# A change to a kernel

A Trainium2 kernel in raw Bass. Each change is traced through the code before it is run; then its result is given, and at the end why.

## The inputs

From the reference program:

~~~python
D_MODEL = 1024
BATCH = 1
SEQ = 256
DEPTH = 1
DEC_BATCH = 8
DEC_SEQ = 8
PAST_LEN = 1024
PAGE_SIZE = 128
SWA_HEADS = 8
SWA_KV_HEADS = 2
SWA_HEAD_DIM = 64
SWA_GROUP = SWA_HEADS // SWA_KV_HEADS
WINDOW = 128
SWA_BLOCK = 128
ATTN_SCALE = SWA_HEAD_DIM ** -0.5
GLA_HEADS = 4
GLA_DK = 64
GLA_DV = 128
GLA_GATE_RANK = 16
GLA_GATE_NORM = 16.0
GLA_CHUNK = 16
GLA_SCALE = GLA_DK ** -0.5
A_WIDTH = SWA_HEADS * SWA_HEAD_DIM
KV_WIDTH = SWA_KV_HEADS * SWA_HEAD_DIM
GLA_K_WIDTH = GLA_HEADS * GLA_DK
B_WIDTH = GLA_HEADS * GLA_DV
IN_SPLITS = (A_WIDTH, KV_WIDTH, KV_WIDTH, GLA_K_WIDTH, GLA_K_WIDTH, B_WIDTH, GLA_GATE_RANK, B_WIDTH, D_MODEL, D_MODEL)
IN_WIDTH = sum(IN_SPLITS)
N_EXPERTS = 32
TOP_K = 4
D_FF = D_MODEL
SWIGLU_ALPHA = 1.702
SWIGLU_LIMIT = 7.0
MOE_BLOCK = 128
NORM_EPS = 1e-5
QK_EPS = 1e-6
NEG_INF = -1e30
kernel_name = "hybrid_swa_sink_gla_moe_step"
_drawn_inputs = setup_inputs
def setup_inputs(seed: int = 0) -> dict:
    key = jax.random.key(seed)
    ks = jax.random.split(key, 32)
    def nrm(k, shape, scale):
        return jax.random.normal(k, shape, jnp.float32) * scale
    win = min(WINDOW, PAST_LEN)
    return {
        "x_prompt": nrm(ks[0], (BATCH, SEQ, D_MODEL), 1.0),
        "x_sample": nrm(ks[1], (DEC_BATCH, DEC_SEQ, D_MODEL), 1.0),
        "cache_swa_k": nrm(ks[2], (DEPTH, DEC_BATCH, win, SWA_KV_HEADS, SWA_HEAD_DIM), 1.0),
        "cache_swa_v": nrm(ks[3], (DEPTH, DEC_BATCH, win, SWA_KV_HEADS, SWA_HEAD_DIM), 1.0),
        "state_gla": nrm(ks[4], (DEPTH, DEC_BATCH, GLA_HEADS, GLA_DK, GLA_DV), 1.0),
        "norm1": 1.0 + nrm(ks[5], (DEPTH, D_MODEL), 0.01),
        "w_in": nrm(ks[6], (DEPTH, D_MODEL, IN_WIDTH), D_MODEL ** -0.5),
        "q_norm": 1.0 + nrm(ks[7], (DEPTH, SWA_HEAD_DIM), 0.01),
        "k_norm": 1.0 + nrm(ks[8], (DEPTH, SWA_HEAD_DIM), 0.01),
        "sinks": nrm(ks[9], (DEPTH, SWA_HEADS), 0.5),
        "w_gk": nrm(ks[10], (DEPTH, GLA_GATE_RANK, GLA_K_WIDTH), GLA_GATE_RANK ** -0.5),
        "b_gk": nrm(ks[11], (DEPTH, GLA_K_WIDTH), 0.01),
        "gla_norm": 1.0 + nrm(ks[12], (DEPTH, GLA_DV), 0.01),
        "w_a": nrm(ks[13], (DEPTH, A_WIDTH, D_MODEL), A_WIDTH ** -0.5),
        "w_b": nrm(ks[14], (DEPTH, B_WIDTH, D_MODEL), B_WIDTH ** -0.5),
        "w_o": nrm(ks[15], (DEPTH, D_MODEL, D_MODEL), D_MODEL ** -0.5),
        "norm2": 1.0 + nrm(ks[16], (DEPTH, D_MODEL), 0.01),
        "w_router": nrm(ks[17], (DEPTH, D_MODEL, N_EXPERTS), D_MODEL ** -0.5),
        "b_router": nrm(ks[18], (DEPTH, N_EXPERTS), 0.01),
        "w1": nrm(ks[19], (DEPTH, N_EXPERTS, D_MODEL, 2 * D_FF), D_MODEL ** -0.5),
        "b1": nrm(ks[20], (DEPTH, N_EXPERTS, 2 * D_FF), 0.01),
        "w2": nrm(ks[21], (DEPTH, N_EXPERTS, D_FF, D_MODEL), D_FF ** -0.5),
        "b2": nrm(ks[22], (DEPTH, N_EXPERTS, D_MODEL), 0.01),
    }
def setup_inputs(seed=0):
    import zlib
    import numpy as np
    out = dict(_drawn_inputs(seed))
    spreads = {}
    factors = {'q_norm': 7.651,
     'k_norm': 5.986,
     'sinks': 35.031,
     'b_gk': 13.007,
     'b1': 8.0,
     'b2': 8.0,
     'gla_norm': 2.897}
    for name, (base, spread) in spreads.items():
        noise = np.random.default_rng([zlib.crc32(name.encode()), seed]).standard_normal(out[name].shape)
        drawn = base * np.exp(spread * noise) if base else spread * noise
        out[name] = __import__('jax').numpy.asarray(drawn.astype(out[name].dtype))
    for name, factor in factors.items():
        out[name] = (out[name] * factor).astype(out[name].dtype)
    return out
~~~

## The kernel

This version passes the check below. Parts that the changes do not touch are left out, as marked.

~~~python
from contextlib import ExitStack
import numpy as np
import concourse.bass as bass
from concourse import mybir
F32 = mybir.dt.float32
I32 = mybir.dt.int32
U32 = mybir.dt.uint32
ALU = mybir.AluOpType
ACT = mybir.ActivationFunctionType
AX = mybir.AxisListType
P = 128
D = 1024
KD = D // P
PROMPT, NSEQ, TSEQ = 256, 8, 8
T = PROMPT + NSEQ * TSEQ
TILES = [(0, 128), (128, 128), (256, 64)]
# ... lines 17 to 24 left out
EXPERTS, TOPK, FF = 32, 4, 1024
SLOTS = 64
PASSES = T // SLOTS
KF = FF // P
NORM_EPS, QK_EPS, NEG = 1e-5, 1e-6, -1e30
SCALE = 0.125
# ... lines 31 to 55 left out
def unit_done(m):
    last = [("va", 2), ("q", 3), ("q", 3), ("qb", 1), ("kb", 1), ("vb", 2), ("vb", 2)]
    return tiles_done(*last[m]) if m < len(last) else FIRST_RB + 2 * (m - 6)
# ... lines 59 to 79 left out
NCONST = _at
def constants():
    c = {n: np.zeros((P, w), np.float32) for n, (_, w) in CONST_AT.items()}
# ... lines 83 to 111 left out
def layer(nc: bass.Bass, x_prompt, x_sample, cache_k, cache_v, state_gla, norm1, w_in, q_norm, k_norm,
          sinks, w_gk, b_gk, gla_norm, w_a, w_b, w_o, norm2, w_router, b_router, w1, b1, w2, b2, consts,
          y_prompt, y_sample, k_prompt, v_prompt, s_prompt, k_sample, v_sample, s_sample):
    with ExitStack() as ctx:
        def sb(name, shape, dt=F32):
            return ctx.enter_context(nc.sbuf_tensor(name, shape, dt))
        def sem(name):
            return ctx.enter_context(nc.semaphore(name))
        ring = sb("ring", [P, RING, 2048])
        cst = sb("cst", [P, NCONST])
        acc = sb("acc", [P, 3, D])
        region2 = sb("region2", [P, 3 * D])
        xnT = sb("xnT", [P, KD, T])
# ... lines 125 to 140 left out
        w_glow = ring[:, 18, 1280:1536].rearrange("p (k c) -> p k c", k=KD)
        wgk = ring[:, 18, 1536:1792]
        b1T = sb("b1T", [P, EXPERTS, 2, KF])
# ... lines 144 to 152 left out
        sel = sb("sel", [P, 3, EXPERTS])
        gates = sb("gates", [P, 3, EXPERTS + 2])
        place = sb("place", [P, 3, EXPERTS + 2])
        most = sb("most", [1, 1], I32)
        def const(name, rows_=P):
            a, w = CONST_AT[name]
            return cst[0:rows_, a:a + w]
# ... lines 160 to 178 left out
        scratch = acc[:, :, :].rearrange("p t c -> p (t c)")
# ... lines 180 to 189 left out
        squares_o = xnT[:, 0:4, :]
        rstd_o = xnT[:, 4:8, :]
# ... lines 192 to 195 left out
        moe2 = xnT[:, :, :].rearrange("p a b -> p (a b)")
        y_sb = moe2[:, 0:D]
        b2r = [tile[0:EXPERTS, 2, 512:D] for tile in (acc, hn)]
        early = moe2[:, 0:2048]
        hT = moe2[:, 1024:2048].rearrange("p (s f t) -> p s f t", s=2, f=KF)
        glu = moe2[:, 2048:2560].rearrange("p (f t) -> p f t", f=KF)
        lin = moe[:, 2048:2560].rearrange("p (f t) -> p f t", f=KF)
        sig_flat = sb("sig", [P, KF * SLOTS])[:, :]
        sig = sig_flat.rearrange("p (f t) -> p f t", f=KF)
        masks = cst[:, CONST_AT["band"][0]:CONST_AT["slot"][0]]
# ... lines 206 to 219 left out
        ps = ctx.enter_context(nc.psum_tensor("ps", [P, 8, 512], F32))
        NB, XB, YB, VB_, WB = 3, 4, 5, 6, 7
        x_in = [sem(f"x_in{t}") for t in range(3)]
        ident_in, consts_in, rows_in, small_in, cache_in = (sem(n) for n in (
            "ident_in", "consts_in", "rows_in", "small_in", "cache_in"))
        b1_in, b1_turned, norm1_in = sem("b1_in"), sem("b1_turned"), sem("norm1_in")
        unit_in = [sem(f"unit_in{m}") for m in range(STREAM_SLOTS)]
        wa_in, wb_in, wo_in, s0_in = (sem(n) for n in ("wa_in", "wb_in", "wo_in", "s0_in"))
        x_again = [sem(f"x_again{t}") for t in range(3)]
# ... lines 229 to 234 stand in the diff
        xy_ready, xy_freed = sem("xy_ready"), sem("xy_freed")
        vw_ready, vw_freed = sem("vw_ready"), sem("vw_freed")
        gates_ready = sem("gates_ready")
        lsp_ready, decay_ready, exps_ready, gla_ops = (sem(n) for n in ("lsp_ready", "decay_ready", "exps_ready", "gla_ops"))
        max_ready, exp_done, p_ready = sem("max_ready"), sem("exp_done"), sem("p_ready")
        pads_ready, sqo_ready, varo_ready, rstdo_ready, ob_done = (sem(n) for n in (
            "pads_ready", "sqo_ready", "varo_ready", "rstdo_ready", "ob_done"))
        merged_ready, mg_ready, mg_freed = (sem(n) for n in ("merged_ready", "mg_ready", "mg_freed"))
        h_psum, h_ready, ss2_ready, base2_ready, rstd2_ready, hn_ready, hnT_psum, hnT_ready, lg_psum = (sem(n) for n in (
            "h_psum", "h_ready", "ss2_ready", "base2_ready", "rstd2_ready", "hn_ready", "hnT_psum", "hnT_ready", "lg_psum"))
        top_ready, gexp_ready, route_ready, pos_psum, gT_copied, sel_ready, gT_psum = (sem(n) for n in (
            "top_ready", "gexp_ready", "route_ready", "pos_psum", "gT_copied", "sel_ready", "gT_psum"))
        lgt_freed, lgp_psum, lgp_copied, twin_psum, rt_scaled, placed_freed = (sem(n) for n in (
            "lgt_freed", "lgp_psum", "lgp_copied", "twin_psum", "rt_scaled", "placed_freed"))
        act_steps, dve_steps = sem("act_steps"), sem("dve_steps")
        b2_in, n2_in = sem("b2_in"), sem("n2_in")
        states_out, y_out = sem("states_out"), sem("y_out")
        stores, count_ready, slots_moved = sem("stores"), sem("count_ready"), sem("slots_moved")
        chunk_in = [[sem(f"chunk_in{m}{h}") for h in range(2)] for m in range(ROOMS)]
        w1_in = [sem(f"w1_in{k}") for k in range(KD)]
        w2_last = [sem(f"w2_last{j}") for j in range(4)]
        w2_in = [sem(f"w2_in{j}") for j in range(4)]
        w1_used, w2_used = sem("w1_used"), sem("w2_used")
        early_in, ahead_in = sem("early_in"), sem("ahead_in")
        pick_ready, gpick_ready, gather_done, xe_ready, gpT_done, gpT_copied = (sem(n) for n in (
            "pick_ready", "gpick_ready", "gather_done", "xe_ready", "gpT_done", "gpT_copied"))
        u_copied, ut_done, glu_biased, glu_ready, lin_biased, lin_ready, sig_ready, prod_ready, h_act = (sem(n) for n in (
            "u_copied", "ut_done", "glu_biased", "glu_ready", "lin_biased", "lin_ready", "sig_ready", "prod_ready", "h_act"))
        y_copied, comb_done, comb_added = (sem(n) for n in ("y_copied", "comb_done", "comb_added"))
        y_half_copied, half_done, half_added = (sem(n) for n in ("y_half_copied", "half_done", "half_added"))
# ... lines 265 to 279 left out
        def x_tile(t):
            return x_sample.rearrange("b t c -> (b t) c") if t == 2 else x_prompt[0, t * P:(t + 1) * P, :]
        def x_half(tokens, half):
            return tokens.rearrange("b t c -> (b t) c")[:, 512 * half:512 * half + 512]
        def order_of(f):
            return f // 4 * 4 + f % 2 * 2 + f // 2 % 2
        block = ctx.enter_context(nc.Block())
        @block.sync
# ... lines 288 to 295 stand in the diff
                             ).then_inc(unit_in[m % STREAM_SLOTS], 16)
            for m in range(STREAM_SLOTS):
                load_unit(m)
                if m == 3:
                    sp.dma_start(cst[:, 2 * P:NCONST], consts[:, 2 * P:NCONST]).then_inc(consts_in, 16)
            for m in range(STREAM_SLOTS, NU):
# ... lines 302 to 318 left out
            for t in range(2):
                sp.dma_start(acc[:, t, :], x_tile(t)).then_inc(x_again[t], 16)
            for half in range(2):
                sp.dma_start(acc[64 * half:64 * half + 64, 2, 0:512], x_half(x_sample, half)
# ... lines 323 to 393 left out
            def store_half(t, half):
                if t < 2:
                    sp.dma_start(y_prompt[0, t * P:(t + 1) * P, 512 * half:512 * half + 512],
                                 acc[:, t, 512 * half:512 * half + 512]).then_inc(y_out, 16)
                else:
                    sp.dma_start(x_half(y_sample, half), acc[64 * half:64 * half + 64, 2, 0:512]).then_inc(y_out, 16)
# ... lines 400 to 402 left out
            with sp.If(busiest > SLOTS):
# ... lines 404 to 410 left out
                sp.wait_ge(comb_added, 3 * (HALF * PASSES + 1))
                sp.nop()
            for t in range(3):
                sp.wait_ge(half_added, t + 1)
                store_half(t, 0)
            for t in range(3):
                sp.wait_ge(comb_added, 3 * HALF + t + 1)
                store_half(t, 1)
            sp.wait_ge(stores, 16 * 20)
# ... lines 420 to 436 stand in the diff
            pool.dma_start(n2_cols[:, :].rearrange("p (h k) -> p h k", h=2),
                           norm2[0].rearrange("(h p k) -> p h k", h=2, p=P)).then_inc(n2_in, 16)
            pool.dma_start(w_glow[:, :, 0:RANK], w_in[0, :, C_GLOW:C_RB].rearrange("(k p) c -> p k c", p=P)).then_inc(small_in, 16)
            for q in range(4):
                pool.dma_start(wgk[32 * q:32 * q + RANK, :], w_gk[0]).then_inc(small_in, 16)
            pool.dma_start(sinkc[:, :], sinks.partition_broadcast(P).rearrange("p a h -> p (a h)")).then_inc(small_in, 16)
# ... lines 443 to 464 left out
            pool.dma_start(s_sample[0].rearrange("b (j a) k v -> (a k) (b j) v", a=2),
                           S_new.rearrange("p b j v -> p (b j) v")).then_inc(states_out, 16)
            for half in range(2):
                pool.dma_start(b2r[half], b2[0, :, 512 * half:512 * half + 512]).then_inc(b2_in, 16)
        @block.tensor
        def _(pe):
# ... lines 471 to 476 stand in the diff
            for t, (t0, r) in enumerate(TILES):
                pe.wait_ge(x_in[t], 16)
                for k in (0, 1, 2, 4, 5, 6, 7, 3):
# ... lines 480 to 485 stand in the diff
                          start=True, stop=True, skip_group_check=True).then_inc(row_psum, 1)
            def vectors_to_columns():
                pe.wait_ge(rows_in, 16 * 5)
                take(N_USES, n_freed, "vectors")
                pe.transpose(ps[:, NB, 0:13], rows[:, :], ident[0:13, 0:13]).then_inc(n_ready, 1)
            unit_at = [0]
            def need_unit(m):
                if m >= unit_at[0]:
                    pe.wait_ge(unit_in[m % STREAM_SLOTS], 16 * (m // STREAM_SLOTS + 1))
                    unit_at[0] = m + 1
            def project(n):
# ... lines 497 to 500 left out
                if kind in ("va", "vb"):
                    t0, r = TILES[j]
                    if kind == "va":
                        for k in range(KD):
                            mm = pe.matmul(ps[0:r, bank, 0:P], xnT[:, k, t0:t0 + r], unit(0)[:, k, P:2 * P],
                                           start=(k == 0), stop=(k == KD - 1))
                    else:
                        for c in range(2):
                            need_unit(5 + c)
                        if j < 2:
                            for c in range(2):
                                for k in range(KD):
                                    mm = pe.matmul(ps[:, bank, UNIT * c:UNIT * c + UNIT], xnT[:, k, t0:t0 + r],
                                                   unit(5 + c)[:, k, :], start=(k == 0), stop=(k == KD - 1))
                        else:
                            for k in range(KD):
                                for c in range(2):
                                    mm = pe.matmul(ps[64 * c:64 * c + 64, bank, 0:UNIT], xnT[:, k, t0:t0 + r],
# ... lines 519 to 521 left out
                if kind == "glow":
                    pe.wait_ge(small_in, 16 * 8)
                    pe.wait_ge(consts_in, 16)
                    for step in range(2):
                        for q in range(4):
                            mm = pe.matmul(ps[32 * q:32 * q + 32, bank, 0:T], w_glow[:, 4 * step + q, :],
                                           xnT[:, 4 * step + q, :], start=(step == 0), stop=(step == 1))
                    mm.then_inc(pj_ready, 1)
                    return
                if kind == "q":
                    for m in (1, 2):
                        need_unit(m)
                    for k in range(KD):
                        for g in range(KVH):
                            mm = pe.matmul(ps[HD * g:HD * g + HD, bank, 0:T], unit(1 + g)[:, k, HD * j:HD * j + HD],
                                           xnT[:, k, :], start=(k == 0), stop=(k == KD - 1))
# ... lines 538 to 542 left out
                for k in range(KD):
                    if n == 0:
                        pe.wait_ge(xnT_ready, k + 1)
                    mm = pe.matmul(ps[:, bank, 0:T], unit(m)[:, k, c:c + P], xnT[:, k, :],
# ... lines 547 to 553 left out
            def gate_logits():
                take(XY_USES, xy_freed, "z")
                pe.wait_ge(pj_freed, tiles_done("glow", 0))
                for j in range(PAIRS):
                    mm = pe.matmul(ps[:, XB + j, 0:T], wgk[:, P * j:P * j + P], glT[:, :], start=True, stop=True)
# ... lines 559 to 604 left out
            def attend(s):
# ... lines 606 to 608 left out
                if s < 4:
                    blocks = [1] if s < 2 else [0, 1]
                    for kb in blocks:
                        for g in range(KVH):
                            mm = pe.matmul(outs[g][:, 0:256], vA[:, s // 2 - 1 + kb, HD * g:HD * g + HD],
                                           pT[:, kb, 2 * g:2 * g + 2, :].rearrange("p h q -> p (h q)"),
                                           start=(kb == blocks[0]), stop=(kb == 1), skip_group_check=True)
                else:
                    for hf in range(2):
                        for g in range(KVH):
                            pe.matmul(outs[g][:, P * hf:P * hf + P], vA[0:64, 2, HD * g:HD * g + HD], pT[0:64, 1, 2 * g + hf, :],
                                      start=True, stop=False, skip_group_check=True)
                        for q in range(4):
                            for g in range(KVH):
                                mm = pe.matmul(outs[g][:, P * hf + 32 * q:P * hf + 32 * q + 32],
                                               cv[:, 4 * hf + q, HD * g:HD * g + HD],
                                               pT[:, 0, 2 * g + hf, 32 * q:32 * q + 32],
                                               start=False, stop=(q == 3), skip_group_check=True)
                mm.then_inc(n_ready, 1)
            def decays(name, tiles):
                take(XY_USES, xy_freed, name)
                pe.wait_ge(gla_ops, 1)
                for t in tiles:
                    t0, r = TILES[t]
# ... lines 633 to 638 left out
            def turn_keys(t):
                take(N_USES, n_freed, f"gkeys{t}")
                pe.wait_ge(gla_ops, 1)
                t0, r = TILES[t]
# ... lines 643 to 645 left out
            def state_steps(which):
                take(XY_USES, xy_freed, f"state{which}")
                pe.wait_ge(n_freed, use(N_USES, f"gkeys{min(which, 2)}"))
                t = min(which, 2)
                for j in range(PAIRS):
                    for c in (0, 2, 1, 3):
                        rows_ = 64 if which < 2 else 32
                        row = rows_ * (c // 2)
                        keys = kB[:, t, c % 2, :] if which < 2 else kMs[:, 2 * (which - 2) + c % 2, :]
# ... lines 655 to 660 left out
            def gla_out(sample):
                take(VW_USES, vw_freed, "gla_s" if sample else "gla_p")
                pe.wait_ge(xy_freed, use(XY_USES, "state1"))
                if sample:
                    pe.wait_ge(pads_ready, 6)
                    pe.wait_ge(s0_in, 16)
                for j in range(PAIRS):
                    bank = ps[:, VB_ + j, 0:2 * (T - PROMPT if sample else PROMPT)].rearrange("p (a q) -> p a q", a=2)
                    if sample:
                        for a in range(2):
                            pe.matmul(bank[:, a, :], vB[:, 2, P * (2 * j + a):P * (2 * j + a) + P], AT_s[:, a, j, :],
                                      start=(a == 0), stop=False, skip_group_check=True)
                        for b in range(NSEQ):
                            s0 = TSEQ * b
                            mm = pe.matmul(bank[:, :, s0:s0 + TSEQ], S0[:, b, j, :],
                                           q_pair[:, :, j, PROMPT + s0:PROMPT + s0 + TSEQ],
                                           start=False, stop=(b == NSEQ - 1), skip_group_check=True)
                    else:
                        for a in range(2):
                            for t in range(2):
                                pe.matmul(bank[:, a, P * t:P * t + P], vB[:, t, P * (2 * j + a):P * (2 * j + a) + P],
                                          AT_p[:, a, t, j, :], start=(a == t == 0), stop=False, skip_group_check=True)
                        for c in range(1, NCH):
                            s0 = CHUNK * c
                            mm = pe.matmul(bank[:, :, s0:s0 + CHUNK], S_all[:, c, j, :], q_pair[:, :, j, s0:s0 + CHUNK],
                                           start=False, stop=(c == NCH - 1), skip_group_check=True)
# ... lines 687 to 722 left out
            def branch(w_sb, operand, m, u):
# ... lines 724 to 727 left out
                for k in range(4):
                    mm = pe.matmul(ps[:, u % 3, 0:T], w_sb[:, k, P * m:P * m + P], operand[:, k, :],
# ... lines 730 to 741 left out
            def project_h(t, c, ks, last=False):
                t0, r = TILES[t]
                for k in ks:
                    if t < 2:
                        mm = pe.matmul(ps[:, (XB, VB_)[t] + c, :], xnT[:, k, t0:t0 + r], wo_sb[c][:, k, :],
                                       start=(k == 0), stop=(k == KD - 1), skip_group_check=True)
                    else:
                        for half in range(2):
                            mm = pe.matmul(ps[64 * half:64 * half + 64, 1, :], xnT[:, k, t0:t0 + r], wo_sb[half][:, k, :],
                                           start=(k == 0), stop=(k == KD - 1), skip_group_check=True)
                if last:
                    mm.then_inc(h_psum, 1)
            def turn_h(t, part=0):
# ... lines 755 to 768 left out
                for bank, k in blocks:
                    mm = pe.transpose(ps[:, bank, P * (k % 4):P * (k % 4) + P], acc[:, t, P * k:P * k + P], ident)
                mm.then_inc(hnT_psum, 1)
            def logit_parts(t, steps=(0, 1)):
                t0, r = TILES[t]
# ... lines 774 to 779 left out
                else:
                    pe.wait_ge(hnT_ready, 4 if steps[-1] else 2)
                for step in steps:
                    for a in range(4):
                        k = 4 * step + a
                        mm = pe.matmul(ps[32 * a:32 * a + 32, (2, 6, 2)[t], 0:r], w_rt[:, k, :], hnT[:, k, t0:t0 + r],
                                       start=(step == 0), stop=(step == 1), skip_group_check=True)
                if steps[-1]:
# ... lines 788 to 793 left out
            def places(t, parts):
# ... lines 795 to 798 left out
                for s in parts:
                    pe.wait_ge(sel_ready, ROUTED.index(s) + 1)
                    rr = TILES[s][1]
                    before = const("before_s" if t == 2 else "before")
                    mm = pe.matmul(ps[:, NB, 0:EXPERTS],
                                   (before if s == t else const("ones"))[0:rr, :], sel[0:rr, s, :],
                                   start=(s == 2), stop=(s == t), skip_group_check=True)
# ... lines 806 to 811 left out
            def pick_part(half, t, last):
                for k in range(4):
                    at = 512 * half + P * k
                    mm = pe.matmul(ps[:, XB + half, P * k:P * k + P], hn[:, t, at:at + P], pick[:, t, :],
                                   start=False, stop=last and k == 3, skip_group_check=True)
                return mm
            def pick_sample():
                for k in range(4):
                    for half in range(2):
                        rows_ = slice(64 * half, 64 * half + 64)
                        pe.matmul(ps[:, XB + half, P * k:P * k + P], hn[rows_, 2, P * k:P * k + P], pick[rows_, 2, :],
                                  start=(k == 0), stop=False, skip_group_check=True)
# ... lines 824 to 836 left out
            pe.wait_ge(pads_ready, 6)
            pe.wait_ge(mg_freed, 2 * KD)
            project_h(2, 0, range(KD), last=True)
# ... lines 840 to 851 left out
            project_h(1, 0, range(2, KD), last=True)
# ... lines 853 to 856 left out
            project_h(0, 1, range(4, KD), last=True)
# ... lines 858 to 863 left out
            project_h(1, 1, range(5, KD), last=True)
# ... lines 865 to 874 left out
            def count_tokens():
                for t, (_, r) in enumerate(TILES):
                    mm = pe.matmul(ps[0:1, NB, 96:128], const("ones")[0:r, 0:1], sel[0:r, t, :],
                                   start=(t == 0), stop=(t == 2))
                mm.then_inc(pos_psum, 1)
            def turn_dense_gates():
                pe.wait_ge(route_ready, 1)
                pe.wait_ge(lgt_freed, 3)
                for t, (t0, r) in enumerate(TILES):
                    mm = pe.transpose(ps[0:EXPERTS, 6, t0:t0 + r], gates[0:r, t, 0:EXPERTS], ident[0:r, 0:r])
                mm.then_inc(gT_psum, 1)
            def gather(p, added):
                pe.wait_ge(pick_ready, p + 3)
                if added is not None:
                    pe.wait_ge(comb_added, added)
# ... lines 890 to 893 left out
            def up(n, which, again=None, first=False):
                if not first:
                    pe.wait_ge(u_copied, n)
                for k in range(KD):
                    if first and k == 4:
                        count_tokens()
                    if which == 0 and k % 4 == 0:
                        pe.wait_ge(xe_ready, n + 1 + k // 4)
                    if again is None:
                        i = CHUNK_AT["w1", n, k // 4]
                        slot = ROOM_ORDER[i % ROOMS] + k % 4
                        if i in (0, ROOMS) and k % 4 < 2:
                            if k % 4 == 0:
                                pe.wait_ge(ahead_in if i else early_in, 16)
                            else:
                                pe.wait_ge(chunk_in[0][0], 16 * LANDED[i, 0])
                        elif k % 2 == 0 and (i, k % 4 // 2) in LANDED:
                            pe.wait_ge(chunk_in[i % ROOMS][k % 4 // 2], 16 * LANDED[i, k % 4 // 2])
                    else:
                        slot = k
                        pe.wait_ge(w1_in[k], 16 * again + 16)
                    weights = early if again is None and n == k == 0 else ring[:, slot, :]
                    columns = weights.rearrange("p (j q x) -> p q j x", q=4, x=4)
                    for q in range(4):
                        o = 64 * (q % 2)
                        mm = pe.matmul(ps[o:o + 64, q // 2, :].rearrange("p (j x) -> p j x", x=4),
                                       xeT[:, k, SLOTS * which:SLOTS * (which + 1)], columns[:, q],
                                       start=(k == 0), stop=(k == KD - 1))
                    mm.then_inc(w1_used, 1)
            def turn(n, first=False):
                pe.wait_ge(u_copied, n + 1)
# ... lines 925 to 934 left out
            def down_end(c, part, loads=None):
                main, j = loads is None, 2 * c + part
                slot = ROOM_ORDER[CHUNK_AT["w2", EXPERTS - 1, 0] % ROOMS] + j if main else j
                pe.wait_ge(w2_last[j], 16 if main else 16 * loads + 16)
                for f in range(4 * part, 4 * part + 4):
                    for a in range(2):
                        at = 512 * (f % 4) + 256 * a
                        mm = pe.matmul(ps[64 * a:64 * a + 64, 7 - c, 0:256], hT[:, 1, order_of(f), :],
                                       ring[:, slot, at:at + 256], start=(f == 0), stop=(f == KF - 1), skip_group_check=True)
                mm.then_inc(w2_used, 1)
            def combine_end(p, c):
                for t, (t0, r) in enumerate(TILES):
# ... lines 947 to 957 stand in the diff
                        if f % 4 == 0 and (i, f // 4) in LANDED:
                            pe.wait_ge(chunk_in[i % ROOMS][f // 4], 16 * LANDED[i, f // 4])
                    elif last:
                        slot = f // 2
                        if f % 2 == 0:
                            pe.wait_ge(w2_last[f // 2], 16 * loads)
                    else:
                        slot = 8 + f // 2
                        if f % 2 == 0:
                            pe.wait_ge(w2_in[f // 2], 16 * loads)
                    for c in range(2):
                        mm = pe.matmul(ps[64 * c:64 * c + 64, 6, :], hT[:, which, order_of(f), :],
                                       ring[:, slot, D * (f % 2) + 512 * c:D * (f % 2) + 512 * c + 512],
                                       start=(f == 0), stop=(f == KF - 1))
                    if f % 2:
                        mm.then_inc(w2_used, 1)
            def turn_gates(p):
                pe.wait_ge(gpick_ready, p + 1)
                pe.wait_ge(xe_ready, 2 * p + 2)
                for t, (t0, r) in enumerate(TILES):
# ... lines 978 to 984 left out
            def add_biases(t, bank):
                if t == 1:
                    pe.wait_ge(comb_added, 1)
                else:
                    pe.wait_ge(b2_in, 32)
                t0, r = TILES[t]
                spread(bank, t, gateT[:, t0:t0 + r], b2r)
            def combine(c, t, bank):
                if bank == XB:
                    pe.wait_ge(comb_added, c)
                t0, r = TILES[t]
                spread(bank, t, gpickT[:, t0:t0 + r], [y_sb[:, 0:512], y_sb[:, 512:D]])
            def body(p, again=None, loads=None, first=False):
                main = again is None
                fresh = first and main
                if first and not main:
                    gather(p, 3 * p + 3)
                up(2 * p, 0, again, first=fresh)
                if not first:
                    down(2 * p - 1, 1, loads)
                elif main:
# ... lines 1006 to 1011 left out
                elif main:
                    pe.wait_ge(gT_copied, 1)
                    add_biases(0, XB)
                up(2 * p + 1, 1, None if main else again + 1)
                if not first:
                    combine(3 * p + 1, 1, XB)
                elif main:
# ... lines 1019 to 1022 left out
                elif main:
                    add_biases(2, 2)
                down(2 * p, 0, None if main else loads + 1, first=fresh)
                pe.wait_ge(comb_added, 3 * p + 3)
                turn(2 * p + 1)
                turn_gates(p)
                gather(p + 1, 3 * p + 3)
# ... lines 1030 to 1049 stand in the diff
                pe.wait_ge(lin_biased, 2 * p + 2)
                down_end(0, 0, b)
# ... lines 1052 to 1060 stand in the diff
            for p in range(HALF - 1):
                body(p, first=p == 0)
            last_body(HALF - 1)
            pe.wait_ge(count_ready, 1)
            busiest = pe.value_load(most[0:1, 0:1], min_val=0, max_val=T)
            with pe.If(busiest > SLOTS):
# ... lines 1067 to 1072 left out
            pe.nop()
        @block.scalar
        def _(act):
            steps = [0]
            def link(ins):
                steps[0] += 1
# ... lines 1079 to 1084 stand in the diff
                r = TILES[t][1]
                act.wait_ge(x_in[t], 16)
                nc.scalar.activation(x_sq[0:r, t, :], acc[0:r, t, :], ACT.Square,
                                     accum_out=small[0:r, t:t + 1]).then_inc(ss_ready, 1)
            def root_x(t):
                r = TILES[t][1]
# ... lines 1091 to 1098 left out
            def evacuate(n):
# ... lines 1100 to 1108 left out
                elif kind in ("va", "vb"):
                    r = TILES[j][1]
# ... lines 1111 to 1213 left out
            def squares_h(t, a, b, into, nth):
                act.wait_ge(h_ready, nth)
                nc.scalar.activation(hn[:, t, a:b], acc[:, t, a:b], ACT.Square,
                                     accum_out=small[:, into:into + 1]).then_inc(ss2_ready, 1)
            def root_h(t):
# ... lines 1219 to 1222 left out
                for half in range(2 if t < 2 else 1):
                    at = slice(512 * half, 512 * half + 512)
                    out = nc.scalar.activation(hn[:, t, at].rearrange("p (k q) -> p q k", q=P),
                                               acc[:, t, at].rearrange("p (q k) -> p q k", k=4), ACT.Copy,
# ... lines 1227 to 1258 left out
            def copy_u(n, first=False):
# ... lines 1260 to 1262 left out
                nc.scalar.copy(u_sb[:, :, :], ps[:, 0:2, :]).then_inc(u_copied, 1)
# ... lines 1264 to 1268 left out
            def copy_y(n, which, combined):
                act.wait_ge(w2_used, 4 * n + 4)
                act.wait_ge(comb_done, combined)
                rows_ = slice(SLOTS * which, SLOTS * which + SLOTS)
                nc.scalar.copy(y_sb[rows_, 0:512], ps[0:64, 6, :])
                nc.scalar.copy(y_sb[rows_, 512:D], ps[64:128, 6, :]).then_inc(y_copied, 1)
# ... lines 1275 to 1286 left out
            def body(p, first=False, main=False):
                copy_u(2 * p, first=first and main)
                if not first:
                    copy_y(2 * p - 1, 1, 3 * p)
                elif main:
                    act.wait_ge(gT_psum, 1)
                    nc.scalar.copy(gateT[:, :], ps[0:EXPERTS, 6, 0:T]).then_inc(gT_copied, 1)
                gate_sigmoid(2 * p, first=first and main)
                copy_u(2 * p + 1)
                copy_y(2 * p, 0, 3 * p + 3)
                copy_gates(p)
# ... lines 1298 to 1305 stand in the diff
                copy_y(2 * p, 0, 3 * p + 3)
                copy_y_end(2 * p + 1, 3 * p + 3)
            HALF = EXPERTS // 2
            body(0, first=True, main=True)
            for i in range(1, HALF - 1):
                body(i)
# ... lines 1312 to 1322 left out
        @block.vector
        def _(dve):
            steps = [0]
            def link(ins):
                steps[0] += 1
                ins.then_inc(dve_steps, 1)
# ... lines 1329 to 1334 stand in the diff
            def mean_x(t):
                r = TILES[t][1]
                dve.wait_ge(ss_ready, t + 1)
                link(dve.tensor_scalar(small[0:r, 4 + t:5 + t], small[0:r, t:t + 1], 1.0 / D, NORM_EPS, ALU.mult, ALU.add))
                dve.reciprocal(small[0:r, 4 + t:5 + t], small[0:r, 4 + t:5 + t]).then_inc(inv_ms_ready, 1)
            def take_row(t):
                t0, r = TILES[t]
# ... lines 1342 to 1349 left out
            for k in range(KD):
                dve.scalar_tensor_tensor(xnT[:, k, :], ps[:, k, 0:T], cols[:, k:k + 1], rstd_row, ALU.mult, ALU.mult
# ... lines 1352 to 1385 left out
            for j in range(PAIRS):
                last = dve.tensor_scalar(zb[:, j, :], ps[:, XB + j, 0:T], cols[:, 16 + j:17 + j], None, ALU.add)
            last.then_inc(xy_freed, 1)
# ... lines 1389 to 1394 left out
            for first, end, c in ((0, PROMPT, CHUNK), (PROMPT, T, TSEQ)):
                b4 = B[:, :, first:end].rearrange("p j (n c) -> p j n c", c=c)
                shape = [P, PAIRS, (end - first) // c, c]
                for dst, at in ((D1, c // 2 - 1), (D2, c - 1)):
                    last = dve.tensor_tensor(dst[:, :, first:end].rearrange("p j (n c) -> p j n c", c=c), b4,
                                             wide(b4[:, :, :, at:at + 1], shape), ALU.subtract)
            last.then_inc(decay_ready, 1)
# ... lines 1402 to 1404 left out
            def softmax_max(s):
# ... lines 1406 to 1408 left out
                for g in range(KVH):
                    bank = ps[:, XB + g, :]
                    if s < 4:
                        w = 256 if s >= 2 else P
                        out = S_at[:, 512 * g:512 * g + 512].rearrange("p (h c) -> p h c", h=2)[:, :, 256 - w:256]
                        last = dve.scalar_tensor_tensor(
                            out, bank.rearrange("p (h c) -> p h c", h=2)[:, :, 0:w], SCALE,
                            wide(const("band")[:, 256 - w:256].unsqueeze(1), [P, 2, w]), ALU.mult, ALU.add)
                    else:
                        last = dve.scalar_tensor_tensor(S_at[:, 384 * g:384 * g + 384], bank[:, 0:384], SCALE,
                                                        const("sample_mask"), ALU.mult, ALU.add)
                last.then_inc(xy_freed, 1)
# ... lines 1421 to 1448 left out
            def mask_decays_prompt():
                dve.wait_ge(xy_ready, use(XY_USES, "decays_p"))
                for a in range(2):
                    last = dve.tensor_tensor(AT_p[:, a, :, :, :].rearrange("p t j s -> p (t j) s"),
                                             ps[:, XB + a, :].rearrange("p (c s) -> p c s", c=4),
                                             wide(const("gla_mask").unsqueeze(1), [P, 4, P]), ALU.mult)
                last.then_inc(xy_freed, 1)
            def mask_decays_sample():
                dve.memset(AT_s[64:128, :, :, :], 0.0)
                dve.wait_ge(xy_ready, use(XY_USES, "decays_s"))
                for a in range(2):
                    last = dve.tensor_tensor(AT_s[0:64, a, :, :],
                                             ps[0:64, XB + a, 0:P].rearrange("p (c s) -> p c s", c=2),
                                             wide(const("gla_smask", 64).unsqueeze(1), [64, 2, 64]), ALU.mult)
                last.then_inc(xy_freed, 1)
# ... lines 1464 to 1471 left out
            def step_states(which):
                dve.wait_ge(xy_ready, use(XY_USES, f"state{which}"))
                if which == 2:
                    dve.wait_ge(s0_in, 16)
                for c in range(4):
                    for j in range(PAIRS):
                        update = ps[:, XB + c // 2, 256 * (c % 2) + P * j:256 * (c % 2) + P * j + P]
                        if which < 2:
                            n = 4 * which + c
                            if n == 0:
                                last = dve.tensor_copy(S_all[:, 1, j, :], update)
                            else:
                                last = dve.scalar_tensor_tensor(S_all[:, n + 1, j, :], S_all[:, n, j, :],
                                                                dec[:, j, n:n + 1], update, ALU.mult, ALU.add)
                        else:
                            b = 4 * (c // 2) + 2 * (which - 2) + c % 2
                            last = dve.scalar_tensor_tensor(S_new[:, b, j, :], S0[:, b, j, :],
                                                            dec[:, j, NCH + b:NCH + b + 1], update, ALU.mult, ALU.add)
                    if which < 2 and c < 3:
                        link(last)
                last.then_inc(xy_freed, 1)
                if which == 0:
# ... lines 1494 to 1547 left out
            for m in range(KD):
# ... lines 1549 to 1552 left out
                dve.tensor_tensor(xnT[:, m, :], gaT[:, m, :], gbT[:, m, :], ALU.add).then_inc(merged_ready, 1)
            def add_h(t, a, b, nth):
                bank = (XB, VB_ + a // 512, 1)[t]
                dve.wait_ge(h_psum, nth)
                dve.tensor_tensor(acc[:, t, a:b], acc[:, t, a:b],
                                  ps[:, bank:bank + (b - a) // 512, :].rearrange("p a b -> p (a b)"), ALU.add
                                  ).then_inc(h_ready, 1)
            def turned_h(t):
                t0 = TILES[t][0]
# ... lines 1562 to 1581 left out
            def choose(t):
# ... lines 1583 to 1593 left out
                dve.tensor_reduce(sel[:, t, :], onehot[t].rearrange("p k e -> p e k"), AX.X, ALU.add
                                  ).then_inc(sel_ready, 1)
                dve.tensor_scalar(top_neg[t], top8[t][:, 0:1], -1.0, None, ALU.mult).then_inc(top_ready, 1)
            def placed(t):
# ... lines 1598 to 1600 left out
                dve.scalar_tensor_tensor(place[:, t, 0:EXPERTS], ps[:, NB, 0:EXPERTS], 1.0, sel[:, t, :],
                                         ALU.add, ALU.mult).then_inc(placed_freed, 1)
                dve.wait_ge(placed_freed, nth)
                dve.tensor_tensor(pick[:, t, :].rearrange("p (e s) -> p e s", e=2), slots_of(2),
                                  wide(place[:, t, 0:2].unsqueeze(2), [P, 2, SLOTS]), ALU.is_equal).then_inc(pick_ready, 1)
            def slots_of(n):
                return wide(const("slot").unsqueeze(1), [P, n, SLOTS])
            def weigh():
# ... lines 1609 to 1615 left out
                for t in range(3):
                    last = dve.tensor_reduce(gates[:, t, 0:EXPERTS], onehot_g[t].rearrange("p k e -> p e k"), AX.X, ALU.add)
                last.then_inc(route_ready, 1)
# ... lines 1619 to 1627 left out
            dve.wait_ge(pads_ready, 6)
# ... lines 1629 to 1648 left out
            def count():
# ... lines 1650 to 1652 left out
            def pick_tokens(p, e):
                dve.wait_ge(gather_done, 2 * p)
                for t in range(3):
                    last = dve.tensor_tensor(pick[:, t, :].rearrange("p (e s) -> p e s", e=2), slots_of(2),
                                             wide(place[:, t, bass.ds(e, 2)].unsqueeze(2), [P, 2, SLOTS]), ALU.is_equal)
                last.then_inc(pick_ready, 1)
            def pick_gates(p, e, fresh=False):
                if not fresh:
                    dve.wait_ge(gpT_done, p)
                for which in range(2):
                    for t, (_, r) in enumerate(TILES):
                        last = dve.tensor_scalar(gpick[0:r, t, SLOTS * which:SLOTS * (which + 1)],
                                                 const("slot", r),
                                                 place[0:r, t, bass.ds(e + which, 1)],
                                                 gates[0:r, t, bass.ds(e + which, 1)], ALU.is_equal, ALU.mult)
                last.then_inc(gpick_ready, 1)
# ... lines 1669 to 1678 left out
            def swiglu(n, e, which, fresh=False):
# ... lines 1680 to 1682 left out
                dve.tensor_tensor(glu, ps[:, 2, :].rearrange("p (f t) -> p f t", f=KF),
                                  wide(b1T[:, bass.ds(e, 1), 0, :].rearrange("p a f -> p (a f)").unsqueeze(2), [P, KF, SLOTS]),
# ... lines 1685 to 1687 left out
                dve.tensor_tensor(lin, ps[:, 3, :].rearrange("p (f t) -> p f t", f=KF),
                                  wide(b1T[:, bass.ds(e, 1), 1, :].rearrange("p a f -> p (a f)").unsqueeze(2), [P, KF, SLOTS]),
# ... lines 1690 to 1698 left out
                dve.tensor_tensor(hT[:, which, :, :], lin, sig, ALU.mult).then_inc(h_act, 1)
            def add(c, t, bank=XB):
                dve.wait_ge(comb_done, c + 1)
                if t < 2:
                    dve.tensor_tensor(acc[:, t, :], acc[:, t, :],
                                      ps[:, bank:bank + 2, :].rearrange("p a b -> p (a b)"), ALU.add).then_inc(comb_added, 1)
                else:
                    dve.tensor_tensor(acc[:, t, 0:512], acc[:, t, 0:512], ps[:, bank, :], ALU.add).then_inc(comb_added, 1)
            def body(p, i, first=False, main=False, last=False):
                fresh = first and main
                if first:
                    take_tokens(p, fresh)
                if fresh:
                    weigh()
                    count()
                pick_gates(p, 2 * i, fresh)
                if not last:
                    pick_tokens(p + 1, 2 * i + 2)
                swiglu(2 * p, 2 * i, 0, fresh)
                if not first or main:
                    for t in range(3):
                        add(3 * p + t, t, (XB, 0 if last else XB, 2)[t])
# ... lines 1721 to 1723 left out
            def tail(p, c0):
                for c in range(2):
                    for t in range(3):
# ... lines 1727 to 1734 left out
                        dve.tensor_tensor(into, into, bank, ALU.add).then_inc(comb_added if c else half_added, 1)
# ... lines 1736 to 1771 left out
~~~

## The check

Each version is built for the chip and then run in the instruction-level simulator with its race detector on. The run must end, and the outputs must be finite and agree with the reference within bounds. A version can fail by a data race, a semaphore race, a deadlock, NaN or inf, wrong values, a read of memory that it has not written, or a refusal by the build. The simulator fills memory that was never written with NaN and refuses most reads of bytes that still belong to an earlier tile.

## Change 1, to the kernel above

~~~diff
--- before.py
+++ after.py
@@ -229,6 +229,7 @@
         ss_ready, inv_ms_ready, rstd_ready = (sem(n) for n in ("ss_ready", "inv_ms_ready", "rstd_ready"))
         xnT_ready = sem("xnT_ready")
         root_warm, row_psum, row_copied = sem("root_warm"), sem("row_psum"), sem("row_copied")
+        blank_ready = sem("blank_ready")
         pj_ready, pj_freed = sem("pj_ready"), sem("pj_freed")
         sq_ready, var_ready, qk_rstd, qk_done = (sem(n) for n in ("sq_ready", "var_ready", "qk_rstd", "qk_done"))
         n_ready, n_freed = sem("n_ready"), sem("n_freed")
@@ -288,8 +289,7 @@
         def _(sp):
             sp.dma_start(acc[:, 0, :], x_tile(0)).then_inc(x_in[0], 16)
             sp.dma_start(cst[:, 0:2 * P], consts[:, 0:2 * P]).then_inc(ident_in, 16)
-            for t in (1, 2):
-                sp.dma_start(acc[0:TILES[t][1], t, :], x_tile(t)).then_inc(x_in[t], 16)
+            sp.wait_ge(x_in[0], 16)
             def load_unit(m):
                 c = W_UNITS[m]
                 sp.dma_start(unit(m), w_in[0, :, c:c + UNIT].rearrange("(k p) c -> p k c", p=P)
@@ -420,17 +420,18 @@
             sp.wait_ge(y_out, 16 * 6)
         @block.gpsimd
         def _(pool):
+            pool.memset(place[:, :, :], 0.0).then_inc(pads_ready, 1)
+            pool.memset(gates[:, :, :], 0.0).then_inc(pads_ready, 1)
+            pool.memset(sel[:, :, :], 0.0).then_inc(pads_ready, 1)
+            pool.memset(w_glow[:, :, :], 0.0).then_inc(pads_ready, 1)
+            pool.memset(wgk[:, :], 0.0).then_inc(pads_ready, 1)
+            pool.wait_ge(x_in[1], 16)
             pool.dma_start(rows[0:8, :], norm2.rearrange("l (k p) -> (l k) p", p=P)).then_inc(rows_in, 16)
             for at, vector in ((10, q_norm), (11, k_norm)):
                 pool.dma_start(rows[at:at + 1, :].rearrange("p (g d) -> p g d", g=KVH),
                                vector.unsqueeze(1).broadcast_to([1, KVH, HD])).then_inc(rows_in, 16)
             pool.dma_start(rows[8:10, :], b_gk.rearrange("l (k p) -> (l k) p", p=P)).then_inc(rows_in, 16)
             pool.dma_start(rows[12:13, :], gla_norm).then_inc(rows_in, 16)
-            pool.memset(place[:, :, :], 0.0).then_inc(pads_ready, 1)
-            pool.memset(gates[:, :, :], 0.0).then_inc(pads_ready, 1)
-            pool.memset(sel[:, :, :], 0.0).then_inc(pads_ready, 1)
-            pool.memset(w_glow[:, :, :], 0.0).then_inc(pads_ready, 1)
-            pool.memset(wgk[:, :], 0.0).then_inc(pads_ready, 1)
             pool.wait_ge(pads_ready, 5)
             pool.memset(vB[64:128, 2, :], 0.0).then_inc(pads_ready, 1)
             pool.wait_ge(unit_in[2], 16)
@@ -471,6 +472,11 @@
             def take(uses, freed, name):
                 if use(uses, name) > 1:
                     pe.wait_ge(freed, use(uses, name) - 1)
+            def spin(operand, count):
+                for _ in range(count):
+                    pe.matmul(ps[:, 2, T:512], operand[:, 0:P], operand, start=True, stop=True, skip_group_check=True)
+            pe.wait_ge(blank_ready, 1)
+            spin(xnT[:, 0, 0:192], 6)
             pe.wait_ge(ident_in, 16)
             pe.wait_ge(norm1_in, 16)
             pe.transpose(ps[:, NB, T:T + 8], norm1_row[:, :], ident[0:8, 0:8]).then_inc(n_ready, 1)
@@ -480,6 +486,8 @@
                     if k == 3 and t == 0:
                         pe.wait_ge(n_freed, use(N_USES, "n1_column"))
                     pe.transpose(ps[:, k, t0:t0 + r], acc[0:r, t, P * k:P * k + P], ident[0:r, 0:r])
+                if t < 2:
+                    spin(cst[:, 0:192], 2 - t)
             for t, (_, r) in enumerate(TILES):
                 pe.wait_ge(rstd_ready, t + 1)
                 pe.matmul(ps[:, 7 - t, T:T + r], small[0:r, 8 + t:9 + t].broadcast_to([r, P]), ident[0:r, 0:r],
@@ -947,11 +955,11 @@
                     out = ps[:, (0, XB)[c] + t, :] if t < 2 else ps[64 * c:64 * c + 64, 2 + c, :]
                     pe.matmul(out, gpickT[:, t0:t0 + r], y_sb[:, 512 * c:512 * c + 512], start=True, stop=True
                               ).then_inc(comb_done if c else half_done, 1)
-            def down(n, which, loads=None, first=False, last=False):
+            def down(n, which, loads=None, first=False, last=False, steps=range(KF)):
                 pe.wait_ge(h_act, n + 1)
                 if not first:
                     pe.wait_ge(y_copied, n)
-                for f in range(KF):
+                for f in steps:
                     if loads is None:
                         i = CHUNK_AT["w2", n, 0]
                         slot = ROOM_ORDER[i % ROOMS] + f // 2
@@ -1030,20 +1038,21 @@
             def last_body(p, again=None, loads=None, b=None):
                 main = again is None
                 up(2 * p, 0, again)
+                down(2 * p - 1, 1, loads)
                 turn(2 * p)
-                down(2 * p - 1, 1, loads)
                 pe.wait_ge(y_copied, 2 * p)
                 pe.wait_ge(gpT_copied, p)
-                pe.wait_ge(u_copied, 2 * p + 1)
                 combine(3 * p, 0, XB)
                 combine(3 * p + 1, 1, 0)
                 pe.wait_ge(lin_biased, 2 * p + 1)
                 combine(3 * p + 2, 2, 2)
                 turn_gates(p)
+                pe.wait_ge(comb_added, 3 * p + 2)
+                up(2 * p + 1, 1, None if main else again + 1)
+                down(2 * p, 0, None if main else loads + 1, steps=range(2))
                 pe.wait_ge(comb_added, 3 * p + 3)
-                up(2 * p + 1, 1, None if main else again + 1)
                 turn(2 * p + 1)
-                down(2 * p, 0, None if main else loads + 1)
+                down(2 * p, 0, None if main else loads + 1, steps=range(2, KF))
                 pe.wait_ge(h_act, 2 * p + 2)
                 pe.wait_ge(gpT_copied, p + 1)
                 pe.wait_ge(u_copied, 2 * p + 2)
@@ -1052,9 +1061,9 @@
                 down_end(0, 1, b)
                 pe.wait_ge(y_copied, 2 * p + 1)
                 down_end(1, 0, b)
-                down_end(1, 1, b)
                 pe.wait_ge(y_half_copied, 1 if main else b + 1)
                 combine_end(p, 0)
+                down_end(1, 1, b)
                 pe.wait_ge(y_copied, 2 * p + 2)
                 combine_end(p, 1)
             HALF = EXPERTS // 2
@@ -1079,6 +1088,8 @@
                 ins.then_inc(act_steps, 1)
                 act.wait_ge(act_steps, steps[0])
             act.dma_start(norm1_row[:, :], norm1.rearrange("l (k p) -> (l k) p", p=P)).then_inc(norm1_in, 16)
+            for t in (1, 2):
+                act.dma_start(acc[0:TILES[t][1], t, :], x_tile(t)).then_inc(x_in[t], 16)
             act.wait_ge(root_warm, 1)
             nc.scalar.activation(small[:, 62:63], small[:, 62:63], ACT.Sqrt)
             def square(t):
@@ -1298,8 +1309,8 @@
                 gate_sigmoid(2 * p + 1)
             def last_body(p):
                 copy_u(2 * p)
+                copy_y(2 * p - 1, 1, 3 * p)
                 gate_sigmoid(2 * p)
-                copy_y(2 * p - 1, 1, 3 * p)
                 copy_gates(p)
                 copy_u(2 * p + 1)
                 gate_sigmoid(2 * p + 1)
@@ -1329,6 +1340,7 @@
                 dve.wait_ge(dve_steps, steps[0])
             def wide(ap, shape):
                 return ap.broadcast_to(shape)
+            dve.memset(xnT[:, 0, 0:192], 0.0).then_inc(blank_ready, 1)
             dve.memset(small[:, 62:63], 1.0).then_inc(root_warm, 1)
             dve.wait_ge(n_ready, use(N_USES, "n1_column"))
             dve.tensor_copy(cols[:, 0:8], ps[:, NB, T:T + 8]).then_inc(n_freed, 1)
~~~

### Trace

1. The hunks in order.
- New semaphore `blank_ready`.
- sp: the loads of `acc` tiles 1 and 2 are removed; `sp.wait_ge(x_in[0], 16)` is added before the unit loads.
- pool: five memsets (`place`, `gates`, `sel`, `w_glow`, `wgk`, each +1 on `pads_ready`) move ahead of the `rows` DMAs; `pool.wait_ge(x_in[1], 16)` is new.
- pe: `spin` writes `ps[:, 2, T:512]`; six spins on `xnT[:, 0, 0:192]` after `blank_ready`.
- pe: spins on `cst[:, 0:192]`, two after tile 0's transposes, one after tile 1's.
- `down` gains `steps`.
- pe `last_body`: `down(2p-1)` before `turn(2p)`; `u_copied >= 2p+1` removed; `comb_added >= 3p+2` before `up(2p+1)`; `down(2p)` split around `turn(2p+1)`. Banks 0 to 3, 6.
- `down_end(1, 1, b)` moves after `combine_end(p, 0)`. Banks 0 to 2, 6.
- act: issues the loads of `acc` tiles 1 and 2 on `x_in[1]`, `x_in[2]`.
- act `last_body`: `copy_y(2p-1)` before `gate_sigmoid(2p)`.
- dve: memset of `xnT[:, 0, 0:192]`, +1 on `blank_ready`.

2. Moved loads. Tile 1 fills `acc[0:128, 1, :]`, tile 2 `acc[0:64, 2, :]`, each +16 on its own semaphore. Readers keep `pe.wait_ge(x_in[t], 16)` and `act.wait_ge(x_in[t], 16)`. The removed sp block held no wait. The issuing engines wait on nothing before these DMAs, so the new waits on `x_in[0]` and `x_in[1]` are met.

3. Pool order. The memsets count 1 to 5, and `pool.wait_ge(pads_ready, 5)` still precedes the `vB` memset (6) and the DMAs into `w_glow` and `wgk`. `rows_in` still totals 5 × 16 = 80, matching `16 * 5`.

4. Spin shapes. T = 320, so the output is 512 − 320 = 192 fp32 columns inside bank 2. The stationary operand is [128, 128], the moving one [128, 192], both fp32 in SBUF. Who writes them first? The dve memset covers exactly columns 0:192 and pe waits `blank_ready >= 1`. `cst[:, 0:192]` lies inside the first load `cst[:, 0:2 * P]` = 0:256, awaited by `pe.wait_ge(ident_in, 16)`.

5. Can the later write of `xnT[:, k, :]` overtake the spins' read? dve passes `dve.wait_ge(n_ready, use(N_USES, "n1_column"))` first. That increment sits on the norm1 transpose, issued after the six spins. The Trainium skill, "PSUM — Partial Sum Buffer", states that matmuls start and complete in program order, and a transpose is a matmul, so the read is finished.

6. Bank 2 during the spins. The copy of `cols` reads bank NB = 3. The row matmuls write banks 7, 6, 5. The spins clear the written bits of bank 2, but the x transposes there are single writes with no open accumulation, and their data in columns 0:320 stays. The read `ps[:, k, 0:T]` uses `rstd_row`, which comes through `row_psum` on matmuls issued after the last spin; the dve wait itself is in lines left out.

7. pe `last_body`, p = HALF − 1 = 15: experts 30 and 31. `down(29)` waits `h_act >= 30` and `y_copied >= 29`, both produced in body 14. The removed `u_copied >= 31` guarded `combine(46, 1, 0)` over banks 0 and 1. `turn(30)` opens with `pe.wait_ge(u_copied, n + 1)` = 31 and still precedes that combine, which closes it.

8. act order at p = 15. `copy_y(29, 1, 45)` waits `w2_used >= 120` and `comb_done >= 45`. `down(29)` brings `w2_used` to 30 × 4 = 120 without needing `gate_sigmoid(30)`; the combines of body 14 give 45. pe now runs `down(29)` before `turn(30)`, so act's new order matches. `turn(30)` needs `copy_u(30)`, earlier on act. No cycle forms.

9. `up(31)` writes banks 0 and 1 (`q // 2`). dve runs `add(45, 0, XB)`, `add(46, 1, 0)`, `add(47, 2, 2)`, raising `comb_added` to 46, 47, 48. Is 47 enough? `add(46)` reads banks 0 and 1 and its increment is the 47th = 3p + 2, so yes. `add(47)` reads bank 2, which `up` does not write. `turn(31)` feeds banks 2 and 3 (read by `swiglu`) and still sits behind `comb_added >= 48`.

10. Split `down(30)`. Part one, f = 0, 1: `start` at f = 0 in bank 6, one `w2_used` increment at f = 1. Part two, f = 2 to 7: increments at 3, 5, 7. The total stays 4, reaching 124 for `copy_y(30)`. The chunk waits fall at f = 0 and f = 4, one per part. `y_copied >= 30` orders the bank 6 write after `copy_y(29)`.

11. Does `turn(31)` disturb the open group in bank 6? Its body is left out; the printed consumers read `ps[:, 2, :]` and `ps[:, 3, :]`, so bank 6 is not indicated. Bank 6 and `turn_gates(15)`: its bank is left out. `down(30)` used to follow `turn(31)`, whose `u_copied >= 32` implied `copy_gates(15)` done; part one now lacks that. In `body`, `turn_gates(14)` is followed by `up(30)` and `down(29)` with `y_copied >= 29`, and act runs `copy_gates` after `copy_y(28)`, so that wait gives no cover; but `up(30)` waits `xe_ready`, whose chain is left out. This point stays open on unseen lines.

12. Liveness of the split. `h_act >= 31` comes from `swiglu(30)`, which needs `gate_sigmoid(30)`, after `copy_y(29)`, available before `turn_gates`. dve does `swiglu(30)` before the three adds, so `comb_added >= 48` needs only `comb_done >= 48` from `combine(47)`, already issued.

13. The tail. `down_end(c, ·)` writes `ps[.., 7 - c, 0:256]`: c = 0 in bank 7, c = 1 in bank 6. `combine_end(15, 0)` now sits inside the c = 1 group. With c = 0 it writes banks 0, 1 and `ps[0:64, 2, :]`, so its `start=True` clears bits of other banks only, and bank 6 keeps accumulating at f = 4 to 7. It reads `y_sb[:, 0:512]`, guarded by `y_copied >= 31` and `y_half_copied >= 1`.

14. Could `y_half_copied` depend on `down_end(1, 1)`? `copy_y_end` is left out. The counter gives 124, then 125, 126 for c = 0 and 127, 128 for c = 1; half 0 is complete at 126, and the count order is unchanged. During `down_end(1, 1)` dve reads banks 0 to 2 after `half_added`'s producers, and pe writes bank 6. `combine_end(15, 1)` still waits `y_copied >= 32`.

15. Weighing. No printed line shows a fault. The open points include, on lines left out, the dve wait of step 6, the bank of `turn_gates` and the waits of `copy_y_end`; how the race detector credits matmul order in step 5 is open too. The riskiest new access is `up(31)` writing banks 0 and 1 earlier, closed by `pe.wait_ge(comb_added, 3 * p + 2)`, the increment of `add(46, 1, 0)`. The version is expected to pass; a data race is the likeliest alternative.

Verdict before the run: it passes the check (chance of passing: 77 in 100).

### Result

The version passed the check. It also gave the right result on a Trainium2 chip.

## Why change 1 passed

A near version failed with a data race:

~~~text
PsumBankConflict: PSUM bank conflict (core 0): DVE READ(ps) and the earlier PE WRITE(ps) both use PSUM bank 2, partitions 0-31, and nothing orders them: the earlier instruction is PE instruction #40 and engine DVE is only synchronized with PE instructions through #37.
Prior Instruction I-710 :  PE Matmult out=[dt.float32@ps_set+1344:[[4096, 128], [1, 192]]] in=[dt.float32@cst_set:[[2186, 128], [1, 192]], dt.float32@cst_set:[[2186, 128], [1, 128]]] start_tensor_calc=True stop_tensor_calc=True tile_size=(128, 128) tile_position=(0, 0) 
[cut]
~~~

From that version to this one:

~~~diff
--- before.py
+++ after.py
@@ -493,5 +493,4 @@
                 pe.matmul(ps[:, 7 - t, T:T + r], small[0:r, 8 + t:9 + t].broadcast_to([r, P]), ident[0:r, 0:r],
                           start=True, stop=True, skip_group_check=True).then_inc(row_psum, 1)
-            spin(cst[:, 0:192], 3)
             def vectors_to_columns():
                 pe.wait_ge(rows_in, 16 * 5)
~~~

The exposed place is bank 2: `spin` writes `ps[:, 2, T:512]` while the DVE loop `for k in range(KD)` reads `ps[:, k, 0:T]`, bank 2 at k = 2. The columns are disjoint (0:320 against 320:512), but the Trainium skill, "PSUM — Partial Sum Buffer", states that two engines on one bank and quadrant collide even at disjoint columns, and the message reports the same rule.

Here all 9 spins (6 + 2 + 1) are issued before the three matmuls ending in `.then_inc(row_psum, 1)`. That page also states that matmuls complete in program order, so a wait on `row_psum` covers every spin. The DVE wait itself is left out, likely in `take_row`.

The near version had `spin(cst[:, 0:192], 3)` after that loop, with no increment. Its message fits: DVE is synchronized through PE #37, likely the last `row_psum` matmul, and #40 is then the third spin. I-710 starts at 1344 = 2 × 512 + 320, writes 192 columns, and reads `cst`. The DVE read is not named; it is likely the k = 2 read. No chip run of the near version is shown; by the skill page an overlap would raise `PSUM_COLLISION`.

The trace in hindsight. Step 6 decided it: the bank 2 read depends on `row_psum` matmuls "issued after the last spin", with the DVE wait left out. Step 15 named `up(31)` as riskiest; the near run points at the spins instead.



Step 14 writes "after `half_added`'s producers"; the DVE reads are themselves those producers, since the add in `tail` with c = 0 increments `half_added`; their wait is left out.

Steps 6, 11 and 14 rested on left-out lines. The pass settles the `turn_gates` bank, `copy_y_end` and matmul-order doubts.

To carry over. When filler matmuls write unused columns of a PSUM bank that another engine reads, check that each is issued before the matmul whose increment the reader waits on, unless something else, such as a wait of PE for the read, orders the two. Disjoint columns in one bank and quadrant give no protection.
